# Rescheduling of the opening projection loop: order of the last matmuls on the four accumulators, and placement of the squared-sum activations of x

A Trainium2 kernel in Tile, reviewed for correctness before it was run.

## The reference

~~~python
import math
import jax
import jax.numpy as jnp
from jax import lax
import numpy as np
D_MODEL = 2048
BATCH = 1
SEQ = 256
DEPTH = 1
BLOCK = 128
N_BRANCH = 4
BRANCH_W = D_MODEL // 4
A_HEADS = 4
A_HD = BRANCH_W // (2 * A_HEADS)
B_WIDTH = BRANCH_W
B_BLOCKS = 8
B_CONV = 4
B_C = 8.0
C_HEADS = 4
C_HD = BRANCH_W // C_HEADS
D_HEADS = 8
D_KV = 2
D_GROUP = D_HEADS // D_KV
D_HD = BRANCH_W // D_HEADS
WINDOW = 128
D_FF = -(-8 * D_MODEL // (3 * 256)) * 256
IN_SIZES = (
    2 * A_HEADS * A_HD, 2 * A_HEADS * A_HD, 2 * A_HEADS * A_HD,
    B_WIDTH, B_WIDTH,
    C_HEADS * C_HD, C_HEADS * C_HD, C_HEADS * C_HD, C_HEADS,
    D_HEADS * D_HD, D_KV * D_HD, D_KV * D_HD,
    N_BRANCH * D_MODEL,
)
IN_COLS = sum(IN_SIZES)
RMS_EPS = 1e-6
NEG_INF = -1e30
kernel_name = 'hybrid_gated_diff_rglru_fox_swa_block'
def rms_norm(x, g):
    xf = x.astype(jnp.float32)
    y = xf * lax.rsqrt(jnp.mean(xf * xf, axis=-1, keepdims=True) + RMS_EPS)
    return (y * g.astype(jnp.float32)).astype(x.dtype)
def alibi_slopes(n):
    return jnp.exp2(-8.0 * jnp.arange(1, n + 1, dtype=jnp.float32) / n)
def diff_attention(q, k, v, lam, slopes):
    B, S, H, _, dh = q.shape
    nb = S // BLOCK
    scale = dh ** -0.5
    qb = q.reshape(B, nb, BLOCK, H, 2, dh).transpose(1, 0, 2, 3, 4, 5)
    kpos = jnp.arange(S)
    def one_block(args):
        qblk, i = args
        qpos = i * BLOCK + jnp.arange(BLOCK)
        dist = (qpos[:, None] - kpos[None, :]).astype(jnp.float32)
        logits = jnp.einsum('bqhmd,bshmd->bmhqs', qblk, k).astype(jnp.float32) * scale
        logits = logits - slopes[:, None, None] * dist
        logits = jnp.where(dist >= 0, logits, NEG_INF)
        p = jax.nn.softmax(logits, axis=-1)
        w = p[:, 0] - lam * p[:, 1]
        return jnp.einsum('bhqs,bshe->bqhe', w.astype(v.dtype), v)
    out = lax.map(one_block, (qb, jnp.arange(nb)))
    return out.transpose(1, 0, 2, 3, 4).reshape(B, S, H, 2 * dh)
def rg_lru_branch(xb, gb, conv_w, conv_b, wa, ba, wx, bx, lam):
    B, S, C = xb.shape
    xc = lax.conv_general_dilated(xb, conv_w[:, None, :], window_strides=(1,),
                                  padding=[(B_CONV - 1, 0)],
                                  dimension_numbers=('NWC', 'WIO', 'NWC'),
                                  feature_group_count=C) + conv_b
    xg = xc.reshape(B, S, B_BLOCKS, C // B_BLOCKS)
    r = jax.nn.sigmoid(jnp.einsum('bsnc,ncd->bsnd', xg, wa).reshape(B, S, C) + ba)
    i = jax.nn.sigmoid(jnp.einsum('bsnc,ncd->bsnd', xg, wx).reshape(B, S, C) + bx)
    log_a = -B_C * r.astype(jnp.float32) * jax.nn.softplus(-lam.astype(jnp.float32))
    a = jnp.exp(log_a)
    u = jnp.sqrt(-jnp.expm1(2.0 * log_a)) * (i * xc).astype(jnp.float32)
    def combine(left, right):
        a1, b1 = left
        a2, b2 = right
        return a1 * a2, a2 * b1 + b2
    _, h = lax.associative_scan(combine, (a, u), axis=1)
    return jax.nn.gelu(gb) * h.astype(xb.dtype)
def forgetting_attention(q, k, v, logf):
    B, S, H, dh = q.shape
    nb = S // BLOCK
    scale = dh ** -0.5
    cum = jnp.cumsum(logf, axis=1).transpose(0, 2, 1)
    qb = q.reshape(B, nb, BLOCK, H, dh).transpose(1, 0, 2, 3, 4)
    cqb = cum.reshape(B, H, nb, BLOCK).transpose(2, 0, 1, 3)
    kpos = jnp.arange(S)
    def one_block(args):
        qblk, cq, i = args
        qpos = i * BLOCK + jnp.arange(BLOCK)
        causal = qpos[:, None] >= kpos[None, :]
        logits = jnp.einsum('bqhd,bshd->bhqs', qblk, k).astype(jnp.float32) * scale
        logits = logits + cq[..., None] - cum[:, :, None, :]
        logits = jnp.where(causal, logits, NEG_INF)
        p = jax.nn.softmax(logits, axis=-1)
        return jnp.einsum('bhqs,bshd->bqhd', p.astype(v.dtype), v)
    out = lax.map(one_block, (qb, cqb, jnp.arange(nb)))
    return out.transpose(1, 0, 2, 3, 4).reshape(B, S, H * dh)
def sliding_window_sink_attention(q, k, v, sinks, slopes):
    B, S, KV, G, dh = q.shape
    nb = S // BLOCK
    scale = dh ** -0.5
    pad = ((0, 0), (BLOCK, 0), (0, 0), (0, 0))
    def band(t):
        tp = jnp.pad(t, pad)
        prev = tp[:, :S].reshape(B, nb, BLOCK, KV, dh)
        cur = tp[:, BLOCK:].reshape(B, nb, BLOCK, KV, dh)
        return jnp.concatenate([prev, cur], axis=2)
    kb, vb = band(k), band(v)
    qb = q.reshape(B, nb, BLOCK, KV, G, dh)
    qi = jnp.arange(BLOCK)
    kj = jnp.arange(2 * BLOCK) - BLOCK
    dist = (qi[:, None] - kj[None, :]).astype(jnp.float32)
    key_pos = jnp.arange(nb)[:, None] * BLOCK + kj[None, :]
    valid = ((dist >= 0) & (dist < WINDOW))[None] & (key_pos >= 0)[:, None, :]
    logits = jnp.einsum('bnqkgd,bnskd->bnkgqs', qb, kb).astype(jnp.float32) * scale
    logits = logits - slopes.reshape(KV, G)[:, :, None, None] * dist
    logits = jnp.where(valid[None, :, None, None], logits, NEG_INF)
    sink = sinks.astype(jnp.float32).reshape(KV, G)[None, None, :, :, None, None]
    m = jnp.maximum(jnp.max(logits, axis=-1, keepdims=True), sink)
    e = jnp.exp(logits - m)
    p = e / (jnp.sum(e, axis=-1, keepdims=True) + jnp.exp(sink - m))
    out = jnp.einsum('bnkgqs,bnskd->bnqkgd', p.astype(v.dtype), vb)
    return out.reshape(B, S, KV * G * dh)
def setup_inputs(seed: int = 0) -> dict:
    key = jax.random.key(seed)
    ks = jax.random.split(key, 26)
    f32 = jnp.float32
    def nrm(k, shape, scale):
        return jax.random.normal(k, shape, f32) * scale
    bw = B_WIDTH // B_BLOCKS
    a8 = jax.random.uniform(ks[15], (DEPTH, B_WIDTH), f32, 0.9, 0.999)
    a0 = a8 ** (1.0 / B_C)
    return {
        'x': nrm(ks[0], (BATCH, SEQ, D_MODEL), 1.0),
        'norm_mix': 1.0 + nrm(ks[1], (DEPTH, D_MODEL), 0.02),
        'w_in': nrm(ks[2], (DEPTH, D_MODEL, IN_COLS), D_MODEL ** -0.5),
        'b_gate': nrm(ks[3], (DEPTH, N_BRANCH * D_MODEL), 0.02),
        'diff_lq1': nrm(ks[4], (DEPTH, A_HD), 0.1),
        'diff_lk1': nrm(ks[5], (DEPTH, A_HD), 0.1),
        'diff_lq2': nrm(ks[6], (DEPTH, A_HD), 0.1),
        'diff_lk2': nrm(ks[7], (DEPTH, A_HD), 0.1),
        'diff_subln': 1.0 + nrm(ks[8], (DEPTH, 2 * A_HD), 0.02),
        'lru_conv_w': nrm(ks[9], (DEPTH, B_CONV, B_WIDTH), B_CONV ** -0.5),
        'lru_conv_b': nrm(ks[10], (DEPTH, B_WIDTH), 0.02),
        'lru_wa': nrm(ks[11], (DEPTH, B_BLOCKS, bw, bw), bw ** -0.5),
        'lru_ba': nrm(ks[12], (DEPTH, B_WIDTH), 0.02),
        'lru_wx': nrm(ks[13], (DEPTH, B_BLOCKS, bw, bw), bw ** -0.5),
        'lru_bx': nrm(ks[14], (DEPTH, B_WIDTH), 0.02),
        'lru_lambda': jnp.log(a0) - jnp.log1p(-a0),
        'fox_b_f': 2.0 + nrm(ks[16], (DEPTH, C_HEADS), 0.5),
        'swa_sinks': nrm(ks[17], (DEPTH, D_HEADS), 0.5),
        'w_branch': nrm(ks[18], (DEPTH, N_BRANCH, BRANCH_W, D_MODEL), BRANCH_W ** -0.5),
        'w_out': nrm(ks[19], (DEPTH, D_MODEL, D_MODEL), D_MODEL ** -0.5),
        'norm_ffn': 1.0 + nrm(ks[20], (DEPTH, D_MODEL), 0.02),
        'w_ffn_gate': nrm(ks[21], (DEPTH, D_MODEL, D_FF), D_MODEL ** -0.5),
        'w_ffn_up': nrm(ks[22], (DEPTH, D_MODEL, D_FF), D_MODEL ** -0.5),
        'w_ffn_down': nrm(ks[23], (DEPTH, D_FF, D_MODEL), D_FF ** -0.5),
        'norm_final': 1.0 + nrm(ks[24], (D_MODEL,), 0.02),
    }
def reference(x, norm_mix, w_in, b_gate, diff_lq1, diff_lk1, diff_lq2, diff_lk2, diff_subln,
              lru_conv_w, lru_conv_b, lru_wa, lru_ba, lru_wx, lru_bx, lru_lambda,
              fox_b_f, swa_sinks, w_branch, w_out, norm_ffn, w_ffn_gate, w_ffn_up, w_ffn_down,
              norm_final):
    B, S, _ = x.shape
    slopes_a = alibi_slopes(A_HEADS)
    slopes_d = alibi_slopes(D_HEADS)
    split_points = []
    acc = 0
    for size in IN_SIZES[:-1]:
        acc += size
        split_points.append(acc)
    h = x
    for l in range(DEPTH):
        u = rms_norm(h, norm_mix[l])
        z = u @ w_in[l]
        (aq, ak, av, bxin, bgate, cq, ck, cv, cf, dq, dk, dv, gz) = jnp.split(z, split_points, axis=-1)
        lam_init = 0.8 - 0.6 * math.exp(-0.3 * l)
        lam = (jnp.exp(jnp.sum(diff_lq1[l].astype(jnp.float32) * diff_lk1[l].astype(jnp.float32)))
               - jnp.exp(jnp.sum(diff_lq2[l].astype(jnp.float32) * diff_lk2[l].astype(jnp.float32)))
               + lam_init)
        ya = diff_attention(aq.reshape(B, S, A_HEADS, 2, A_HD), ak.reshape(B, S, A_HEADS, 2, A_HD),
                            av.reshape(B, S, A_HEADS, 2 * A_HD), lam, slopes_a)
        ya = (rms_norm(ya, diff_subln[l]) * (1.0 - lam_init)).reshape(B, S, BRANCH_W)
        yb = rg_lru_branch(bxin, bgate, lru_conv_w[l], lru_conv_b[l], lru_wa[l], lru_ba[l],
                           lru_wx[l], lru_bx[l], lru_lambda[l])
        logf = jax.nn.log_sigmoid((cf + fox_b_f[l]).astype(jnp.float32))
        yc = forgetting_attention(cq.reshape(B, S, C_HEADS, C_HD), ck.reshape(B, S, C_HEADS, C_HD),
                                  cv.reshape(B, S, C_HEADS, C_HD), logf)
        yd = sliding_window_sink_attention(dq.reshape(B, S, D_KV, D_GROUP, D_HD),
                                           dk.reshape(B, S, D_KV, D_HD), dv.reshape(B, S, D_KV, D_HD),
                                           swa_sinks[l], slopes_d)
        gates = jax.nn.sigmoid(gz + b_gate[l]).reshape(B, S, N_BRANCH, D_MODEL)
        branches = (ya, yb, yc, yd)
        mixed = gates[:, :, 0] * (branches[0] @ w_branch[l, 0])
        for n in range(1, N_BRANCH):
            mixed = mixed + gates[:, :, n] * (branches[n] @ w_branch[l, n])
        h = h + mixed @ w_out[l]
        v = rms_norm(h, norm_ffn[l])
        h = h + (jax.nn.silu(v @ w_ffn_gate[l]) * (v @ w_ffn_up[l])) @ w_ffn_down[l]
    return rms_norm(h, norm_final)
_drawn_inputs = setup_inputs
def setup_inputs(seed=0):
    import zlib
    import numpy as np
    out = dict(_drawn_inputs(seed))
    spreads = {}
    factors = {'norm_mix': 2.989,
     'b_gate': 8.0,
     'diff_lk1': 4.223,
     'diff_lq2': 4.431,
     'diff_subln': 19.555,
     'lru_ba': 22.145,
     'lru_bx': 46.198,
     'swa_sinks': 44.648,
     'norm_ffn': 4.325,
     'norm_final': 22.847,
     'lru_conv_b': 4.82}
    for name, (base, spread) in spreads.items():
        noise = np.random.default_rng([zlib.crc32(name.encode()), seed]).standard_normal(out[name].shape)
        drawn = base * np.exp(spread * noise) if base else spread * noise
        out[name] = jnp.asarray(drawn.astype(out[name].dtype))
    for name, factor in factors.items():
        out[name] = (out[name] * factor).astype(out[name].dtype)
    return out
~~~

## The kernel before

This version passed the check below.

Parts that the change does not touch are left out, as marked.

~~~python
from contextlib import ExitStack
import concourse.bass as bass
import concourse.tile as tile
from concourse import mybir
from concourse.masks import make_identity
from concourse._compat import with_exitstack
F32 = mybir.dt.float32
F32R = mybir.dt.float32r
AF = mybir.ActivationFunctionType
ALU = mybir.AluOpType
AX = mybir.AxisListType
P = 128
S = 256
D = 2048
NKT = D // P
DFF = 5632
NFT = DFF // P
NEG = -1.0e30
EPS = 1.0e-6
LAM_INIT = 0.2
C_AQ, C_AK, C_AV, C_BX, C_BG, C_CQ, C_CK, C_CV, C_CF, C_GZ = (
    0, 512, 1024, 1536, 2048, 2560, 3072, 3584, 4096, 4868)
W_CF = 772
# ... lines 24 to 31 left out
):
# ... lines 33 to 41 left out
    const = ctx.enter_context(tc.tile_pool(name="const", bufs=1))
    small = ctx.enter_context(tc.tile_pool(name="small", bufs=2))
    wp = ctx.enter_context(tc.tile_pool(name="wp", bufs=4))
    uv = ctx.enter_context(tc.tile_pool(name="uv", bufs=1))
    ps_acc, ps_tmp = ExitStack(), ExitStack()
    psa = ps_acc.enter_context(tc.tile_pool(name="psa", bufs=2, space=bass.MemoryType.PSUM))
    psb = ps_tmp.enter_context(tc.tile_pool(name="psb", bufs=4, space=bass.MemoryType.PSUM, side="right"))
# ... lines 49 to 59 left out
    def bank():
        if late["psum"] is None:
            return psb.tile([P, 512], F32, tag="ps", name="ps")
        late["turn"] = (late["turn"] + 1) % 4
        return late["psum"].tile([P, 512], F32, tag=f"p{(1, 5, 7, 6)[late['turn']]}", name="ps")
    def rd(t):
        return t.bitcast(F32)
    ident = const.tile([P, P], F32, name="ident")
    pg = const.tile([NKT, P], F32, name="pg")
    nc.scalar.dma_start(pg, norm_mix[0].rearrange("(k p) -> k p", p=P))
    make_identity(nc, ident)
    mhalf = const.tile([P, 8], F32, name="mhalf")
    nc.vector.memset(mhalf, -0.5)
    warm = const.tile([P, 8], F32, name="warm")
    act(warm, mhalf, AF.Square)
    def rsqrt(o, ms, n, scale=None):
        t = ms if scale is None else small.tile([P, n], F32, tag=f"rq_t{n}", name="rq_t")
        y = small.tile([P, n], F32, tag=f"rq_y{n}", name="rq_y")
        z = small.tile([P, n], F32, tag=f"rq_z{n}", name="rq_z")
# ... lines 79 to 85 left out
    def log1p_series(o, e, n):
        t = small.tile([P, n], F32, tag=f"lp_t{n}", name="lp_t")
        z2 = small.tile([P, n], F32, tag=f"lp_z{n}", name="lp_z2")
        acc = small.tile([P, n], F32, tag=f"lp_a{n}", name="lp_a")
# ... lines 90 to 98 left out
    def wpiece(src, nk, n, pin=False):
        raw = wp.tile([P, nk, n], F32, tag="raw", name="raw", bufs=4)
        nc.sync.dma_start(raw, src.rearrange("(k p) n -> p k n", p=P))
        hi = wp.tile([P, nk, n], F32R, tag="whi", name="whi")
        lo = wp.tile([P, nk, n], F32R, tag="wlo", name="wlo")
        ins = (act(hi, raw), tt(lo, raw, rd(hi), ALU.subtract))
        if pin:
            for i in ins:
                tc.keep_in_program_order(i)
        return hi, lo
    def mm3(acc, xh, xl, kt, t, wh, wl, first, last, pin=False):
        a = xh[:, kt, t * P:(t + 1) * P]
        b = xl[:, kt, t * P:(t + 1) * P]
        for x_, w_, st, sp_ in ((a, wh, first, False), (a, wl, False, False), (b, wh, False, last)):
            m = nc.tensor.matmul(acc, x_, w_, start=st, stop=sp_)
            if pin:
                tc.keep_in_program_order(m)
    later = []
    parity = [0]
    def chunk(w, xh, xl, nkt, at=4, tail=0):
        parity[0] ^= 1
        accs = [psa.tile([P, 512], F32, tag=f"acc{parity[0]}", name="acc") for _ in range(2)]
        rest = []
        for k0 in range(0, nkt, 2):
            if k0 == at:
                while later:
                    later.pop(0)()
            hi, lo = wpiece(w[k0 * P:(k0 + 2) * P, :], 2, 512)
            for j in range(2):
                kt = k0 + j
                for t in range(2):
                    if t and kt >= nkt - tail:
                        rest.append((kt, hi[:, j, :], lo[:, j, :]))
                        continue
                    mm3(accs[t], xh, xl, kt, t, hi[:, j, :], lo[:, j, :], kt == 0, kt == nkt - 1,
                        pin=kt >= nkt - tail)
        for kt, h, lo in rest:
            mm3(accs[1], xh, xl, kt, 1, h, lo, kt == 0, kt == nkt - 1, pin=True)
        return accs
    def trans_bank(nat, c0, nblk, pin=False):
        pt = bank()
        for i in range(nblk):
            for t in range(2):
                m = nc.tensor.transpose(pt[:, i * S + t * P:i * S + (t + 1) * P],
                                        nat[:, t, (c0 + i) * P:(c0 + i + 1) * P], ident)
                if pin:
                    tc.keep_in_program_order(m)
        return pt
    def to_T(nat, th, tl, kt0, nblk=4, c0=0, gcol=None, pin=False, also=None, pin_pe=False):
        for i in range(0, nblk, 2):
            pt = trans_bank(nat, c0 + i, 2, pin_pe)
            if gcol is None:
                h = th[:, kt0 + i:kt0 + i + 2, :].rearrange("p a b -> p (a b)")
                lo = tl[:, kt0 + i:kt0 + i + 2, :].rearrange("p a b -> p (a b)")
                act(h, pt)
                tt(lo, pt, rd(h), ALU.subtract)
            else:
                if also is not None and (kt0 + i) // 2 in also[0]:
                    s_i = also[0].index((kt0 + i) // 2)
                    v, w = s_temp()
                    for j in range(2):
                        act(v[:, j, :], pt[:, j * S:(j + 1) * S], scale=gcol(i + j))
                    s_sums(v, also[1][:, s_i], also[2][:, s_i], w)
                for j in range(2):
                    g = gcol(i + j)
                    ins = (act(th[:, kt0 + i + j, :], pt[:, j * S:(j + 1) * S], scale=g),
                           stt(tl[:, kt0 + i + j, :], pt[:, j * S:(j + 1) * S], g,
                               rd(th[:, kt0 + i + j, :]), ALU.mult, ALU.subtract))
                    if pin:
                        for m in ins:
                            tc.keep_in_program_order(m)
# ... lines 170 to 177 left out
    def s_temp(v_too=True):
        e = late["sx"].tile([P, 3, 512], F32, tag="se", name="s_temp", bufs=1)
        return e[:, 0, :].rearrange("p (a b) -> p a b", a=2), e[:, 1, :].rearrange("p (a b) -> p a b", a=4)
    def mm3s(acc, a, w, first, last, pin=False):
        for x_, w_, st, sp_ in ((a[0], w[0], first, False), (a[0], w[1], False, False), (a[1], w[0], False, last)):
            m = nc.tensor.matmul(acc, x_, w_, start=st, stop=sp_)
            if pin:
                tc.keep_in_program_order(m)
    def s_weights(wl, wr, kp):
        sx, nb = late["sx"], late["sx_bufs"]
        rows = slice(kp * 2 * P, (kp + 1) * 2 * P)
        x_ = sx.tile([P, 4, 512], F32, tag="sx", name="sx", bufs=nb)
        nc.sync.dma_start(x_[:, 0:2, :], wr[rows, :].rearrange("(k p) n -> p k n", p=P))
        nc.sync.dma_start(x_[:, 2:4, :], wl[rows, :].rearrange("(k p) n -> p k n", p=P))
        e = sx.tile([P, 3, 512], F32, tag="se", name="se", bufs=1)
        h, lo = (sx.tile([P, 4, 512], F32R, tag=t, name=t, bufs=nb) for t in ("sh", "sl"))
        eh, el = (sx.tile([P, 3, 512], F32R, tag=t, name=t, bufs=nb) for t in ("seh", "sel"))
        tt(e[:, 0, :], x_[:, 0, :], x_[:, 1, :], ALU.add)
        tt(x_[:, 0, :], x_[:, 0, :], x_[:, 2, :], ALU.add)
        tt(e[:, 1, :], x_[:, 0, :], x_[:, 1, :], ALU.add)
        tt(e[:, 2, :], e[:, 1, :], x_[:, 3, :], ALU.add)
        act(h, x_)
        tt(lo, x_, rd(h), ALU.subtract)
        act(eh, e)
        tt(el, e, rd(eh), ALU.subtract)
        t1, r2, l1, l2 = ((h[:, i, :], lo[:, i, :]) for i in range(4))
        t3, t2, t4 = ((eh[:, i, :], el[:, i, :]) for i in range(3))
        return l1, l2, r2, t1, t2, t3, t4
    def run_later():
        while later:
            later.pop(0)()
    def pair(wl, wr, nkp, skps, a_of, upool=None, split=0, quiet=False, at_mid=None, order=None, own=False):
        pq = late["psum"]
        qt = [late["acc"].tile([P, 2, 512], F32, tag=f"q{t}", name=f"q{t}") for t in range(2)]
        q = [[qt[t][:, i, :] for i in range(2)] for t in range(2)]
        p = {}
        ns = len(skps)
        left = {(0, 0): 2 * nkp - ns, (0, 1): 2 * nkp - ns, (1, 0): 2 * nkp - ns, (1, 1): 2 * (nkp - ns),
                1: ns, 5: ns, 6: ns, 7: ns}
        begun = set()
        u = None
        if own:
            left[1, 0], left[1, 1] = left[1, 0] - 2 * split, left[1, 1] - 2 * split
            left[2, 0] = left[2, 1] = 2 * split
            q = q + [[None, None]]
        def go(i, a, w, pin=False):
            left[i] -= 1
            if i in (1, 5, 6, 7) and i not in begun:
                p[i] = pq.tile([P, 512], F32, tag=f"p{i}", name=f"p{i}")
            if i in ((2, 0), (2, 1)) and i not in begun:
                q[2][i[1]] = pq.tile([P, 512], F32, tag=f"p{(1, 5)[i[1]]}", name="last")
            mm3s(q[i[0]][i[1]] if isinstance(i, tuple) else p[i], a, w, i not in begun, left[i] == 0, pin)
            begun.add(i)
        held = []
        for n_kp, kp in enumerate(order or range(nkp)):
            if n_kp == late["at"] and (not skps or min(skps) > n_kp) and not quiet:
                run_later()
            blk, sums = a_of(kp, kp in skps)
            if kp in skps:
                l1, l2, r2, t1, t2, t3, t4 = s_weights(wl, wr, kp)
                go(1, blk(0, 0), l1)
                go(5, sums(0), t1)
                go(7, sums(2), t3)
                go(6, sums(1), t2)
                go((0, 0), blk(1, 0), l2)
                go((0, 1), sums(3), r2)
                go((1, 0), blk(1, 1), t4)
                if kp == max(skps):
                    u = upool.tile([P, 4, 512], F32, tag="u", name="u", bufs=1)
                    act(u[:, 0, :], p[1])
                    tt(u[:, 1, :], u[:, 0, :], p[6], ALU.add)
                    tt(u[:, 2, :], u[:, 1, :], p[7], ALU.add)
                    tt(u[:, 1:4:2, :], p[5].unsqueeze(1).to_broadcast([P, 2, 512]), u[:, 1:3, :], ALU.subtract)
                    if at_mid is not None:
                        at_mid(u)
                    run_later()
                continue
            rows = slice(kp * 2 * P, (kp + 1) * 2 * P)
            ws = [wpiece(w[rows, :], 2, 512) for w in (wl, wr)]
            todo = [((t, i), [(blk(j, t), (ws[i][0][:, j, :], ws[i][1][:, j, :])) for j in range(2)])
                    for t in range(2) for i in range(2)]
            if kp >= nkp - split:
                held.append(todo)
                continue
            for i, prods in todo:
                for a, w in prods:
                    go(i, a, w)
        for n in range(4):
            for todo in held:
                i, prods = todo[n]
                if own and i[0] == 1:
                    i = (2, i[1])
                for a, w in prods:
                    go(i, a, w, pin=True)
        return (qt + [q[2]] if own else qt), u
    def nat_out(nat, dst, name):
        for i in (0, 2):
            pt = trans_bank(nat, i, 2)
            o = nat[:, :, i * P:(i + 2) * P]
            act(o, pt.rearrange("p (a b) -> p a b", a=2))
            d = late["dram"].tile([P, 2 * S], F32, name=f"{name}{i // 2}")
            nc.gpsimd.dma_start(d.rearrange("p (a b) -> p a b", a=2), o)
            dst.append(d)
    def a_tiles(th, tl, kps=(), sh=None, sl=None):
        def of(kp, with_sums):
            def blk(j, t):
                o = slice(t * P, (t + 1) * P)
                return th[:, 2 * kp + j, o], tl[:, 2 * kp + j, o]
            def sums(i):
                n = kps.index(kp)
                return sh[:, n, i, :], sl[:, n, i, :]
            return blk, sums
        return of
    y12 = ExitStack()
    yp = y12.enter_context(tc.tile_pool(name="yp", bufs=1))
    gx = ExitStack()
    gp = gx.enter_context(tc.tile_pool(name="gp", bufs=2, side="right"))
    att = ExitStack()
    ap_ = att.enter_context(tc.tile_pool(name="attn", bufs=1, side="right"))
    uth = uv.tile([P, NKT, S], F32R, tag="th", name="uth")
    utl = uv.tile([P, NKT, S], F32R, tag="tl", name="utl")
    zb = const.tile([P, 512], mybir.dt.bfloat16, name="zb")
    nc.vector.memset(zb, 0.0)
    warm_ps = bank()
    def pe_warm(n):
        for _ in range(n):
            tc.keep_in_program_order(nc.tensor.matmul(warm_ps, zb[:, :P], zb, start=True, stop=True))
    pe_warm(6)
    ptg = bank()
    nc.tensor.transpose(ptg[:, :NKT], pg, ident[:NKT, :NKT])
    gmix = const.tile([P, NKT], F32, name="gmix")
    nc.vector.tensor_copy(gmix, ptg[:, :NKT])
    ss = small.tile([P, 2, 4], F32, name="ss")
    xq_tiles = []
    accd = [psa.tile([P, 512], F32, tag=f"acc{1 - i // 2}", name="acc") for i in range(4)]
    n1 = W_CF - 512
    def x_load(kt):
        if kt % 4 == 0:
            xq_tiles.append(gp.tile([P, 2, 512], F32, tag="gate" if kt % 8 else "mixed", name="xq"))
        c0 = kt % 4 * P
        nc.sync.dma_start(xq_tiles[-1][:, :, c0:c0 + S],
                          x[:, kt * P:(kt + 2) * P].rearrange("(t p) n -> p t n", p=P))
    def x_trans(kt):
        pt = trans_bank(xq_tiles[kt // 4], kt % 4, 1)[:, :S]
        g = gmix[:, kt:kt + 1]
        tc.keep_in_program_order(act(uth[:, kt, :], pt, scale=g))
        tc.keep_in_program_order(stt(utl[:, kt, :], pt, g, rd(uth[:, kt, :]), ALU.mult, ALU.subtract))
    x_load(0)
    x_trans(0)
    pe_warm(3)
    for kt in range(NKT):
        hi, lo = wpiece(w_in[kt * P:(kt + 1) * P, C_CF:C_CF + W_CF], 1, W_CF, pin=True)
        if kt == 1:
            x_load(2)
        elif kt % 2 == 0 and 2 <= kt < NKT - 2:
            x_load(kt + 2)
        if kt < NKT - 1:
            x_trans(kt + 1)
        for t in range(2):
            mm3(accd[t][:, :n1], uth, utl, kt, t, hi[:, 0, :n1], lo[:, 0, :n1], kt == 0, kt == NKT - 1)
        for t in range(2):
            mm3(accd[2 + t], uth, utl, kt, t, hi[:, 0, n1:], lo[:, 0, n1:], kt == 0, kt == NKT - 1)
        if kt % 4 in (1, 2):
            junk = ap_.tile([P, 512], F32, tag="junk", name="junk")
            q, t = kt // 4, kt % 4 - 1
            tc.keep_in_program_order(act(junk, xq_tiles[q][:, t, :], AF.Square, accum_out=ss[:, t, q:q + 1]))
    pr = ap_.tile([P, P], F32, name="pr")
    nc.gpsimd.memset(pr, 0.0)
    nc.gpsimd.dma_start(pr[0:16, :], norm_ffn[0].rearrange("(k p) -> k p", p=P))
    nc.gpsimd.dma_start(pr[16:32, :], lru_conv_w[0].rearrange("k (j p) -> (k j) p", p=P))
    nc.gpsimd.dma_start(pr[32:36, :], lru_conv_b[0].rearrange("(j p) -> j p", p=P))
    nc.gpsimd.dma_start(pr[36:40, :], lru_ba[0].rearrange("(j p) -> j p", p=P))
    nc.gpsimd.dma_start(pr[40:44, :], lru_bx[0].rearrange("(j p) -> j p", p=P))
    nc.gpsimd.dma_start(pr[44:48, :], lru_lambda[0].rearrange("(j p) -> j p", p=P))
    nc.gpsimd.dma_start(pr[48:49, :], diff_subln)
    ptp = bank()
    nc.tensor.transpose(ptp[:, :P], pr, ident)
    prm = const.tile([P, 64], F32, name="prm")
    nc.vector.tensor_copy(prm, ptp[:, :64])
    gffn = prm[:, 0:16]
    gsub = small.tile([P, 1], F32, name="gsub", bufs=1)
    ts(gsub, prm[:, 48:49], 1.0 - LAM_INIT, None, ALU.mult)
    wab = ap_.tile([P, 4, P], F32, name="wab")
    wxb = ap_.tile([P, 4, P], F32, name="wxb")
    for wt, src in ((wab, lru_wa), (wxb, lru_wx)):
        nc.gpsimd.memset(wt, 0.0)
        v = src[0].rearrange("(j two) c d -> two c j d", two=2)
        nc.gpsimd.dma_start(wt[0:64, :, 0:64], v[0])
        nc.gpsimd.dma_start(wt[64:128, :, 64:128], v[1])
    sinks = ap_.tile([P, 8], F32, name="sinks")
    nc.gpsimd.dma_start(sinks, swa_sinks[0].partition_broadcast(P))
    foxb = ap_.tile([P, 4], F32, name="foxb")
    nc.gpsimd.dma_start(foxb, fox_b_f[0].partition_broadcast(P))
    dl = ap_.tile([P, 4, 64], F32, name="dl")
    for i, v in enumerate((diff_lq1, diff_lq2, diff_lk1, diff_lk2)):
        nc.gpsimd.dma_start(dl[:, i, :], v[0].partition_broadcast(P))
    nba = ap_.tile([P, S], F32, name="nba")
    nc.gpsimd.iota(nba, pattern=[[1, S]], base=-P, channel_multiplier=-1,
                   allow_small_or_imprecise_dtypes=True)
    nc.gpsimd.affine_select(out=nba, in_=nba, pattern=[[-1, S]], compare_op=ALU.is_ge,
                            fill=NEG, base=P, channel_multiplier=1)
    nbd = ap_.tile([P, S], F32, name="nbd")
    nc.gpsimd.affine_select(out=nbd, in_=nba, pattern=[[1, S]], compare_op=ALU.is_ge,
                            fill=NEG, base=-1, channel_multiplier=-1)
    cmask = ap_.tile([P, S], F32, name="cmask")
    nc.gpsimd.memset(cmask, 0.0)
    nc.gpsimd.affine_select(out=cmask, in_=cmask, pattern=[[-1, S]], compare_op=ALU.is_ge,
                            fill=NEG, base=P, channel_multiplier=1)
    tri = ap_.tile([P, S], F32, name="tri")
    nc.gpsimd.memset(tri, 1.0)
    nc.gpsimd.affine_select(out=tri, in_=tri, pattern=[[1, S]], compare_op=ALU.is_ge,
                            fill=0.0, base=0, channel_multiplier=-1)
    hmask = ap_.tile([P, 2], F32, name="hmask")
    nc.gpsimd.memset(hmask, 1.0)
    nc.gpsimd.affine_select(out=hmask[:, 0:1], in_=hmask[:, 0:1], pattern=[[0, 1]], compare_op=ALU.is_ge,
                            fill=0.0, base=63, channel_multiplier=-1)
    nc.gpsimd.affine_select(out=hmask[:, 1:2], in_=hmask[:, 1:2], pattern=[[0, 1]], compare_op=ALU.is_ge,
                            fill=0.0, base=-64, channel_multiplier=1)
    ms = small.tile([P, 2], F32, name="ms", bufs=1)
    nc.vector.tensor_reduce(out=ms, in_=ss, axis=AX.X, op=ALU.add)
    rstd = const.tile([P, 2], F32, name="rstd")
    rsqrt(rstd, ms, 2, 1.0 / D)
    rstd8 = const.tile([P, 2], F32, name="rstd8")
    ts(rstd8, rstd, 0.125, None, ALU.mult)
    rstdc = const.tile([P, 2], F32, name="rstdc")
    ts(rstdc, rstd, float(P) ** -0.5, None, ALU.mult)
    def evac_nat(accs, r, tag="nat"):
        t4 = ap_.tile([P, 2, 512], F32, tag=tag, name="nat4", bufs=3 if tag == "nat" else None)
        act(t4[:, 0, :], accs[0], scale=r[:, 0:1])
        ts(t4[:, 1, :], accs[1], r[:, 1:2], None, ALU.mult)
        return t4
    def t4tile(name):
        return ap_.tile([P, 4, S], F32, tag="t4", name=name, bufs=6)
    def qT_of(nat, name):
        qT = t4tile(name)
        for i in (0, 2):
            pt = trans_bank(nat, i, 2)
            act(qT[:, i:i + 2, :].rearrange("p a b -> p (a b)"), pt)
        return qT
    def y_out(yn, n, gcol=None):
        yh = yp.tile([P, 4, S], F32R, tag=f"yh{n}", name="yh")
        yl = yp.tile([P, 4, S], F32R, tag=f"yl{n}", name="yl")
        to_T(yn, yh, yl, 0, gcol=gcol)
        return yh, yl
    def softmax_T(pw, nkt):
        pt = bank()
        for i in range(2):
            for kt in range(nkt):
                nc.tensor.transpose(pt[:, (i * nkt + kt) * P:(i * nkt + kt + 1) * P],
                                    pw[:, i, kt * P:(kt + 1) * P], ident)
        wT = ap_.tile([P, 2, 2 * P], F32, tag="wT", name="wT", bufs=2)
        act(wT[:, :, :nkt * P], pt[:, :2 * nkt * P].rearrange("p (a b) -> p a b", a=2))
        return wT
    cfx = ap_.tile([P, 2, 4], F32, name="cfx")
    dqn = ap_.tile([P, 2, 512], F32, tag="nat", name="dqn", bufs=3)
    dkd = ap_.tile([P, 2, 2, 2, 64], F32, name="dkd")
    dvn = ap_.tile([P, 2, P], F32, name="dvn")
    for t in range(2):
        act(dqn[:, t, 0:256], accd[t][:, 4:260], scale=rstd8[:, t:t + 1])
        stt(cfx[:, t, :], accd[t][:, 0:4], rstd[:, t:t + 1], foxb, ALU.mult, ALU.add)
        ts(dqn[:, t, 256:512], accd[2 + t][:, 0:256], rstd8[:, t:t + 1], None, ALU.mult)
        kk = accd[2 + t][:, 256:384].rearrange("p (g d) -> p g d", g=2)
        for d2 in range(2):
            act(dkd[:, t, :, d2, :], kk, scale=rstd[:, t:t + 1])
        ts(dvn[:, t, :], accd[2 + t][:, 384:512], rstd[:, t:t + 1], None, ALU.mult)
    def branch_D():
        qT = qT_of(dqn, "dqT")
        kp = t4tile("dkp").rearrange("p (g h) s -> p g h s", g=2)
        for g in range(2):
            pt = bank()
            for t in range(2):
                nc.tensor.transpose(pt[:, t * P:(t + 1) * P],
                                    dkd[:, t, g].rearrange("p a b -> p (a b)"), ident)
            act(kp[:, g, 0, :], pt[:, :S], scale=hmask[:, 0:1])
            ts(kp[:, g, 1, :], pt[:, :S], hmask[:, 1:2], None, ALU.mult)
        nsink = ap_.tile([P, 8], F32, name="nsink")
        tc.keep_in_program_order(ts(nsink, sinks, -1.0, None, ALU.mult))
        yn = ap_.tile([P, 2, 512], F32, tag="nat", name="ynD", bufs=3)
        for qb in range(2):
            nk = (qb + 1) * P
            nkt = qb + 1
            bias = nbd if qb else nbd[:, P:S]
            py = bank()
            den = small.tile([P, 8], F32, tag="den", name="den")
            for j in range(4):
                g = j // 2
                pl = bank()
                nc.tensor.matmul(pl[:, :2 * nk], qT[:, j, qb * P:(qb + 1) * P], kp[:, g, :, 0:nk],
                                 start=True, stop=True)
                L = ap_.tile([P, 2, S], F32, tag="L", name="L", bufs=4)[:, :, :nk]
                for hf in range(2):
                    stt(L[:, hf, :], bias, 2.0 ** -(2 * j + hf + 1), pl[:, hf * nk:(hf + 1) * nk],
                        ALU.mult, ALU.add)
                nm = small.tile([P, 2], F32, tag="nm", name="nm")
                nc.vector.tensor_reduce(out=nm, in_=L, axis=AX.X, op=ALU.max, negate=True)
                tt(nm, nm, nsink[:, 2 * j:2 * j + 2], ALU.min)
                sd = small.tile([P, 2], F32, tag="sd", name="sd")
                tt(sd, sinks[:, 2 * j:2 * j + 2], nm, ALU.add)
                act(sd, sd, AF.Exp)
                sm = small.tile([P, 2], F32, tag="sm", name="sm")
# ... lines 478 to 490 left out
    yD = branch_D()
    acc_bx = chunk(w_in[:, C_BX:C_BX + 512], uth, utl, NKT)
    bxn = evac_nat(acc_bx, rstd)
    def to_ch(nat, dst):
# ... lines 495 to 497 left out
    xbp = ap_.tile([P, 4, S + 3], F32, name="xbp")
# ... lines 499 to 506 left out
    sp = small.tile([P, 4], F32, name="sp", bufs=1)
    nl = small.tile([P, 4], F32, name="nl", bufs=1)
# ... lines 509 to 514 left out
    nsp8 = small.tile([P, 4], F32, name="nsp8", bufs=1)
# ... lines 516 to 540 left out
    for j in range(4):
        nc.vector.tensor_tensor_scan(hh[:, j, :], aa[:, j, :], q4[:, j, :], 0.0, ALU.mult, ALU.add)
    acc_bg = chunk(w_in[:, C_BG:C_BG + 512], uth, utl, NKT)
    bgn = evac_nat(acc_bg, rstd)
    gb = t4tile("gb")
# ... lines 546 to 548 left out
    yBh = yp.tile([P, 4, S], F32R, tag="yh1", name="yh")
    yBl = yp.tile([P, 4, S], F32R, tag="yl1", name="yl")
    act(f4(yBh), f4(gb))
    tt(f4(yBl), f4(gb), rd(f4(yBh)), ALU.subtract)
    nlf = small.tile([P, 8], F32, name="nlf", bufs=1)
    cx = cfx.rearrange("p a b -> p (a b)")
    cneg = small.tile([P, 8], F32, name="cneg", bufs=1)
# ... lines 556 to 566 left out
    ncq = small.tile([P, 8], F32, name="ncq", bufs=1)
    nc.vector.tensor_copy(ncq, pcq[:, 0:8])
    acc = chunk(w_in[:, C_CQ:C_CQ + 512], uth, utl, NKT)
    cqT = qT_of(evac_nat(acc, rstdc), "cqT")
    acc = chunk(w_in[:, C_CK:C_CK + 512], uth, utl, NKT)
    ckT = qT_of(evac_nat(acc, rstd), "ckT")
    acc = chunk(w_in[:, C_CV:C_CV + 512], uth, utl, NKT)
    cvn = evac_nat(acc, rstd)
    def branch_C():
        yn = ap_.tile([P, 2, 512], F32, tag="nat", name="ynC", bufs=3)
        for qb in range(2):
# ... lines 578 to 581 left out
            sm = small.tile([P, 4], F32, tag="smc", name="smc")
            for j in range(2):
                L = ap_.tile([P, 2, S], F32, tag="L", name="L", bufs=4)[:, :, :nk]
# ... lines 585 to 595 left out
                nm = small.tile([P, 2], F32, tag="nm", name="nm")
# ... lines 597 to 611 left out
    lamt = small.tile([P, 4], F32, name="lamt", bufs=1)
# ... lines 613 to 616 left out
    ts(lamt[:, 2:3], lamt[:, 2:3], LAM_INIT, None, ALU.subtract)
    acc = chunk(w_in[:, C_AQ:C_AQ + 512], uth, utl, NKT)
    aqT = qT_of(evac_nat(acc, rstd8), "aqT")
    acc = chunk(w_in[:, C_AK:C_AK + 512], uth, utl, NKT)
    akn = evac_nat(acc, rstd)
    akp = [t4tile("akp").rearrange("p (a b) c -> p a b c", a=2) for _ in range(2)]
    for i in (0, 2):
# ... lines 624 to 626 left out
        ts(akp[i // 2][:, :, 1, :], pv, hmask[:, 1:2], None, ALU.mult)
    acc = chunk(w_in[:, C_AV:C_AV + 512], uth, utl, NKT)
    avn = evac_nat(acc, rstd)
    def branch_A():
        yn = ap_.tile([P, 2, 512], F32, tag="nat", name="ynA", bufs=3)
        for qb in range(2):
# ... lines 633 to 636 left out
            sm = small.tile([P, 4, 2], F32, tag="sma", name="sma")
            rc = small.tile([P, 4], F32, tag="rca", name="rca")
            for j in range(2):
                W = ap_.tile([P, 2, S], F32, tag="L", name="W", bufs=4)[:, :, :nk]
                for hf in range(2):
# ... lines 642 to 645 left out
                    L = ap_.tile([P, 2, S], F32, tag="L", name="L", bufs=4)[:, :, :nk]
                    stt(L, bias.unsqueeze(1).to_broadcast([P, 2, nk]), 2.0 ** -(2 * (h + 1)),
                        pl[:, :2 * nk].rearrange("p (a b) -> p a b", a=2), ALU.mult, ALU.add)
                    nm = small.tile([P, 2], F32, tag="nm", name="nm")
# ... lines 650 to 661 left out
            r0 = small.tile([P, 4], F32, tag="r0a", name="r0a")
# ... lines 663 to 665 left out
            sq = ap_.tile([P, 512], F32, tag="junk", name="sqa")
            tt(sq, yn[:, qb, :], yn[:, qb, :], ALU.mult, nc.gpsimd)
            m4 = small.tile([P, 4], F32, tag="m4", name="m4")
# ... lines 669 to 674 left out
    late["dram"] = ctx.enter_context(tc.tile_pool(name="dr", bufs=1, space=bass.MemoryType.DRAM))
# ... lines 676 to 678 left out
    for n, c in ((1, 0), (1, 1), (3, 0), (3, 1)):
        if n == 1:
            mixed_of[c] = gp.tile([P, 2, 512], F32, tag="mixed", name="mixed")
        mixed = mixed_of[c]
        col = n * D + c * 512
        bb = gp.tile([P, 512], F32, tag="bb", name="bb")
        nc.gpsimd.dma_start(bb, b_gate[0, col:col + 512].partition_broadcast(P))
        ag = chunk(w_in[:, C_GZ + col:C_GZ + col + 512], uth, utl, NKT)
        gate = gp.tile([P, 2, 512], F32, tag="gate", name="gate")
        for t in range(2):
# ... lines 689 to 699 left out
    late["psum"] = ctx.enter_context(tc.tile_pool(name="pp", bufs=1, space=bass.MemoryType.PSUM, side="right"))
    late["acc"] = ctx.enter_context(tc.tile_pool(name="pq", bufs=1, space=bass.MemoryType.PSUM))
    s2 = ExitStack()
    GS = (0, 3, 6)
    mp = gx.enter_context(tc.tile_pool(name="mp", bufs=1, side="right"))
    usp = s2.enter_context(tc.tile_pool(name="usp", bufs=1, side="right"))
    ush = usp.tile([P, len(GS), 4, P], F32R, name="ush")
    usl = usp.tile([P, len(GS), 4, P], F32R, name="usl")
    late["sx"], late["sx_bufs"] = s2.enter_context(tc.tile_pool(name="sx2", bufs=1, side="right")), 1
    for i, kp in enumerate(GS):
        v, w = s_temp()
        tt(v, rd(uth[:, 2 * kp:2 * kp + 2, :]), rd(utl[:, 2 * kp:2 * kp + 2, :]), ALU.add)
        s_sums(v, ush[:, i], usl[:, i], w)
    u_of = a_tiles(uth, utl, GS, ush, usl)
    for n, cc in ((2, 0), (0, 0), (1, 1), (3, 1), (2, 1), (0, 1)):
        col = n * D + cc * 1024
        bb = mp.tile([P, 1024], F32, tag="bb2", name="bb2")
        nc.gpsimd.dma_start(bb, b_gate[0, col:col + 1024].partition_broadcast(P))
        col += C_GZ
        q, gate = pair(w_in[:, col:col + 512], w_in[:, col + 512:col + 1024], NKT // 2, GS, u_of, mp,
                       split=1)
        for t in range(2):
# ... lines 722 to 728 left out
        for i in range(2):
            if n == 1:
                mixed_of[2 * cc + i] = gp.tile([P, 2, 512], F32, tag="mixed", name="mixed")
        for t in range(2):
            for i in range(2):
                g, m = gate[:, 2 * t + i, :], mixed_of[2 * cc + i][:, t, :]
                tt(m if n == 1 else g, g, pp[t][:, i, :], ALU.mult)
                if n != 1:
                    tt(m, m, g, ALU.add)
        if n == 0 and cc == 0:
            for c in range(2):
                later.append(lambda c=c: nat_out(mixed_of[c], merged, f"mrg{c}_"))
    s2.close()
    y12.close()
    hp = ctx.enter_context(tc.tile_pool(name="hp", bufs=1))
    hn = hp.tile([P, 2, D], F32, name="hn")
    fp = ctx.enter_context(tc.tile_pool(name="fp", bufs=1))
    FS = (0, 2, 3, 5)
    vsh = fp.tile([P, len(FS), 4, P], F32R, name="vsh")
    vsl = fp.tile([P, len(FS), 4, P], F32R, name="vsl")
    s3 = ExitStack()
    mxp = s3.enter_context(tc.tile_pool(name="mxp", bufs=1, side="right"))
    late["sx"] = mxp
    mt = [[mxp.tile([P, NKT // 2, S], F32R, name=f"m{hl}{half}") for hl in "hl"] for half in (0, 1)]
    vth = uv.tile([P, NKT, S], F32R, tag="th", name="vth")
    vtl = uv.tile([P, NKT, S], F32R, tag="tl", name="vtl")
    ss2 = small.tile([P, 2, 2], F32, name="ss2", bufs=1)
    def m_of(kp, s):
        return a_tiles(*mt[kp // 4])(kp % 4, s)
    for c in (2, 3):
        later.append(lambda c=c: to_T(mixed_of[c], mt[1][0], mt[1][1], 4 * (c - 2), pin_pe=True))
    def m_split(kp, s):
        if kp > 3:
            return m_of(kp, s)
        if kp % 2 == 0:
            late["m"] = gp.tile([P, 2, 512], F32, tag="gate", name="mload")
        v = late["m"][:, kp % 2, :]
        nc.sync.dma_start(v, merged[kp])
        h, lo = (t[:, 2 * kp:2 * kp + 2, :].rearrange("p a b -> p (a b)") for t in mt[0])
        act(h, v)
        tt(lo, v, rd(h), ALU.subtract)
        return m_of(kp, s)
    def sumsq(dst, src, n):
        junk = fp.tile([P, 4, 512], F32, tag="u", name="junk2").rearrange("p a b -> p (a b)")[:, :n]
        act(junk, src, AF.Square, accum_out=dst)
    late["at"] = 2
    for cc in range(2):
        cs = slice(cc * 1024, (cc + 1) * 1024)
        nc.sync.dma_start(hn[:, :, cs], x[:, cs].rearrange("(t p) n -> p t n", p=P))
        q, _ = pair(w_out[:, cc * 1024:cc * 1024 + 512], w_out[:, cc * 1024 + 512:(cc + 1) * 1024], NKT // 2, (),
                    m_of if cc else m_split, split=1)
        for t in range(2):
# ... lines 781 to 783 left out
        for c in (2 * cc, 2 * cc + 1):
            later.append(lambda c=c: to_T(hn[:, :, c * 512:(c + 1) * 512], vth, vtl, 4 * c, also=(FS, vsh, vsl),
                                          gcol=lambda i: gffn[:, 4 * c + i:4 * c + i + 1]))
    s3.close()
    gx.close()
    rstd2 = const.tile([P, 2], F32, name="rstd2")
    ms2 = small.tile([P, 2], F32, name="ms2", bufs=1)
    nc.vector.tensor_reduce(out=ms2, in_=ss2, axis=AX.X, op=ALU.add)
    rsqrt(rstd2, ms2, 2, 1.0 / D)
    sx = ctx.enter_context(tc.tile_pool(name="sxp", bufs=1))
# ... lines 794 to 796 left out
    for f in range(DFF // 512):
        fs = slice(f * 512, (f + 1) * 512)
        q, u = pair(w_fg[:, fs], w_fu[:, fs], NKT // 2, () if f == 0 else FS if f % 2 else (0, 3, 5), v_of, fp, split=1)
        hd = fp.tile([P, 2, 512], F32, tag="hd", name="hd")
        if u is None:
# ... lines 802 to 804 left out
        else:
# ... lines 806 to 809 left out
            tt(hd, u[:, 0:4:2, :], u[:, 1:4:2, :], ALU.mult)
        later.append(lambda hd=hd, f=f: nat_out(hd, hid, f"hid{f}_"))
    ht_first = sx.tile([P, 4, 512], F32, tag="sx", name="ht_first", bufs=2)
    for kp in range(4):
        nc.sync.dma_start(ht_first[:, kp, :], hid[kp])
    fin = uv.tile([P, 2 * D], F32, tag="th", name="fin")
    gfin = fin[:, :D]
    nc.gpsimd.dma_start(gfin, norm_final.partition_broadcast(P))
    ss3 = small.tile([P, 2, 3], F32, name="ss3", bufs=1)
    ah = uv.tile([P, 4, 2, 2 * S], F32R, tag="tl", name="ah")
    DSS = ((3, 6, 9, 12), (0, 4, 7, 10, 13))
    def h_of(cc, kp, with_sums):
        if cc == 0 and kp < 4:
            v = ht_first[:, kp, :]
        else:
            v = fin[:, D + kp % 3 * 512:D + (kp % 3 + 1) * 512]
            nc.sync.dma_start(v, hid[kp])
        if cc == 0 and kp < 2:
            hi, lo = (t[:, kp].rearrange("p a b -> p (a b)") for t in (vsh, vsl))
        else:
            hi, lo = ah[:, kp % 4, 0, :], ah[:, kp % 4, 1, :]
        act(hi, v)
        tt(lo, v, rd(hi), ALU.subtract)
        if with_sums:
            i = (DSS[cc].index(kp) + 2) % len(FS)
            s_sums(v.rearrange("p (a b) -> p a b", a=2), vsh[:, i], vsl[:, i],
                   fin[:, D + 1536:].rearrange("p (a b) -> p a b", a=4))
        def blk(j, t):
            o = slice(j * S + t * P, j * S + (t + 1) * P)
            return hi[:, o], lo[:, o]
        return blk, lambda n: (vsh[:, i, n, :], vsl[:, i, n, :])
    for cc in range(2):
# ... lines 842 to 848 left out
        for t in range(2):
# ... lines 850 to 859 left out
            for i in range(2):
# ... lines 861 to 864 left out
                if i == 0:
                    tt(o, o, gfin[:, cols], ALU.mult, None if t else nc.gpsimd)
                    ms3, r, z, r3, p3 = (small.tile([P, 1], F32, tag=f"r3{k}", name="r3") for k in range(5))
# ... lines 868 to 882 left out
_INS = ['x', 'norm_mix', 'w_in', 'b_gate', 'diff_lq1', 'diff_lk1', 'diff_lq2', 'diff_lk2', 'diff_subln',
# ... lines 884 to 886 left out
_OUTS = [((1, 256, 2048), 'float32')]
def kernel(**inputs):
# ... lines 889 to 895 left out
    for name in _INS:
        a = _np.ascontiguousarray(inputs[name])
        arrays[f"in_{name}_dram"] = a
        args.append(nc.dram_tensor(f"in_{name}_dram", a.shape, _mybir.dt.from_np(a.dtype), kind="ExternalInput").ap())
    for i, (shape, dtype) in enumerate(_OUTS):
        dt = _mybir.dt.from_np(_np.dtype(dtype))
        args.append(nc.dram_tensor(f"out_{i}_dram", shape, dt, kind="ExternalOutput").ap())
# ... lines 903 to 908 left out
~~~

## The change

The first loop projects x onto the 772 columns that start at `C_CF`, while x is still being loaded, transposed and split into high and low parts. The change holds back the wide (512-column) products of the second-last trip until the narrow products of the last trip are issued, and pins the tail. The narrow accumulators then finish earlier and their evacuation can overlap the remaining wide products. The eight squared-sum activations for the RMS norm move to the trips in `SQ_AT`, so that the statistics are complete before the end of the loop.

~~~diff
--- before.py
+++ after.py
@@ -323,8 +323,10 @@
         tc.keep_in_program_order(act(uth[:, kt, :], pt, scale=g))
         tc.keep_in_program_order(stt(utl[:, kt, :], pt, g, rd(uth[:, kt, :]), ALU.mult, ALU.subtract))
     x_load(0)
     x_trans(0)
+    SQ_AT = (1, 2, 5, 6, 8, 9, 11, 12)
+    wide = []
     pe_warm(3)
     for kt in range(NKT):
         hi, lo = wpiece(w_in[kt * P:(kt + 1) * P, C_CF:C_CF + W_CF], 1, W_CF, pin=True)
         if kt == 1:
@@ -333,14 +335,18 @@
             x_load(kt + 2)
         if kt < NKT - 1:
             x_trans(kt + 1)
         for t in range(2):
-            mm3(accd[t][:, :n1], uth, utl, kt, t, hi[:, 0, :n1], lo[:, 0, :n1], kt == 0, kt == NKT - 1)
-        for t in range(2):
-            mm3(accd[2 + t], uth, utl, kt, t, hi[:, 0, n1:], lo[:, 0, n1:], kt == 0, kt == NKT - 1)
-        if kt % 4 in (1, 2):
+            mm3(accd[t][:, :n1], uth, utl, kt, t, hi[:, 0, :n1], lo[:, 0, :n1], kt == 0, kt == NKT - 1,
+                pin=kt >= NKT - 2)
+        wide.append((kt, hi[:, 0, n1:], lo[:, 0, n1:]))
+        while wide and kt != NKT - 2:
+            k, h, l_ = wide.pop(0)
+            for t in range(2):
+                mm3(accd[2 + t], uth, utl, k, t, h, l_, k == 0, k == NKT - 1, pin=k >= NKT - 2)
+        if kt in SQ_AT:
             junk = ap_.tile([P, 512], F32, tag="junk", name="junk")
-            q, t = kt // 4, kt % 4 - 1
+            q, t = divmod(SQ_AT.index(kt), 2)
             tc.keep_in_program_order(act(junk, xq_tiles[q][:, t, :], AF.Square, accum_out=ss[:, t, q:q + 1]))
     pr = ap_.tile([P, P], F32, name="pr")
     nc.gpsimd.memset(pr, 0.0)
     nc.gpsimd.dma_start(pr[0:16, :], norm_ffn[0].rearrange("(k p) -> k p", p=P))
~~~

## The check

The check is the build for the chip, then a run in the instruction-level simulator with its race detector on. The run must end, and the outputs must be finite and agree with the reference within bounds. The ways it can end:

A. it passes
B. a data race: two accesses to the same memory (SBUF, PSUM or DRAM) that nothing orders, a PSUM bank conflict among them
C. a semaphore race: a wait that different increments can meet, or an increment or clear that is not ordered with a wait and can change what the wait sees
D. deadlock or hang: instructions wait on each other for ever, whether the build finds the cycle, the simulator stops, or the run times out
E. NaN or inf turns up in an output or on the way
F. wrong values: finite, but they differ from the reference by more than the check allows
G. a read of memory that was never written or still holds another tile's data, or an access out of bounds
H. the build refuses the kernel: no space, an operand or instruction that the hardware rules do not allow, or a check of the builder such as low-precision accumulation
I. the chip stops the program with an error

## The review, before the run

**Deferred wide products.** `wide` gets one entry per trip. It is drained at once on every trip except kt = 14; trip 15 drains 14 and then 15. Each of the 16 products is issued once, in ascending order. `k == 0` gives `start` and `k == NKT - 1` gives `stop`, both taken from the popped `k`, so the flags are right. The `while` ends because each pass pops.

**Weight slots.** `whi` and `wlo` have four slots. Holding trip 14 until trip 15 keeps two alive, and nothing asks for a fifth. Trip 15's `wpiece` needs the slot of trip 11, whose products were issued long before. There is no slot cycle.

**Pins.** The pinned PE sequence is narrow 14, narrow 15, wide 14, wide 15. Its inputs are the splits of trips 14 and 15, whose pinned ACT and DVE work comes earlier in the code and needs none of those matmuls. The unpinned transposes for kt = 15 are written at trip 14, before narrow 15. No wait points backwards.

**PSUM.** The four `accd` tiles are two tags of two buffers, as before. Narrow and wide groups have separate tiles of one bank each. The skill's PSUM page says `first_mm` clears accumulate bits across its bank, so separate banks keep interleaved groups safe.

**x tiles.** The four `xq` tiles alternate between `mixed` and `gate`, two slots each, so none is recycled inside the loop. `junk` has one slot and is only written.

**Squares against loads.** This is the place that deserves the least trust. Each square reads a whole 512-column row: `xq_tiles[q][:, t, :]`. One `x_load` fills only 256 columns, so a quarter needs two loads. By `x_load(kt + 2)` on even trips 2 to 12, plus `x_load(2)` at trip 1, the quarters are complete at these trips:
- q = 0: `x_load(0)` before the loop and `x_load(2)` at trip 1. The squares are at 1 and 2, after the load in code order. Safe.
- q = 1: `x_load(4)` at trip 2 and `x_load(6)` at trip 4. The squares are at 5 and 6. Safe.
- q = 2: `x_load(8)` at trip 6 and `x_load(10)` at trip 8. The squares are at 8 and 9, and the load precedes the square within trip 8. Safe.
- q = 3: `x_load(12)` at trip 10 and `x_load(14)` at trip 12. The squares are at **11** and 12.

At kt = 11, `divmod(SQ_AT.index(11), 2)` is `divmod(6, 2)`, or (3, 0). The tile exists, because trip 10 appended it, but only columns 0:256 are written. Columns 256:512 are written by `x_load(14)` one trip later. The old code squared this quarter at trips 13 and 14, after that load.

Tile takes dependencies from code order. It therefore makes the later DMA wait for this read, and scheduling cannot put the load first. The square also carries `keep_in_program_order`.

The slot is the second `gate` buffer of `gp`, and no visible code writes it before this tile. The read meets 256 never-written columns on every partition, which the simulator holds as NaN.

If the read itself were let through, `ss[:, 0, 3]` would be NaN, and then `ms`, `rstd[:, 0]` and every quantity scaled for the first 128 rows. Trip 12 (t = 1) is sound because `x_load(14)` is issued earlier in that trip.

The access is ordered, so this is not a race. The root is a read of unwritten memory. NaN on the way is the other form in which the check could report it.

Chances: A 3%, B 1%, C 1%, D 2%, E 29%, F 2%, G 60%, H 1%, I 1%.

Forecast: G

## The result

The version read memory that it had not written, or went out of bounds.

~~~text
RuntimeError: Attempt to read data for sbuf tensor xq_378 (id: 57) accessed memory that's partially uninitialized
~~~

## The repair

A later version passed the same check. Against the failing version:

~~~diff
--- before.py
+++ after.py
@@ -318,19 +318,19 @@
         nc.sync.dma_start(xq_tiles[-1][:, :, c0:c0 + S],
                           x[:, kt * P:(kt + 2) * P].rearrange("(t p) n -> p t n", p=P))
     def x_trans(kt):
         pt = trans_bank(xq_tiles[kt // 4], kt % 4, 1)[:, :S]
         g = gmix[:, kt:kt + 1]
         tc.keep_in_program_order(act(uth[:, kt, :], pt, scale=g))
         tc.keep_in_program_order(stt(utl[:, kt, :], pt, g, rd(uth[:, kt, :]), ALU.mult, ALU.subtract))
     x_load(0)
     x_trans(0)
-    SQ_AT = (1, 2, 5, 6, 8, 9, 11, 12)
+    SQ_AT = (1, 2, 5, 6, 9, 10, 12, 13)
     wide = []
     pe_warm(3)
     for kt in range(NKT):
         hi, lo = wpiece(w_in[kt * P:(kt + 1) * P, C_CF:C_CF + W_CF], 1, W_CF, pin=True)
         if kt == 1:
             x_load(2)
         elif kt % 2 == 0 and 2 <= kt < NKT - 2:
             x_load(kt + 2)
         if kt < NKT - 1:
~~~

## Why

The fault is in `SQ_AT = (1, 2, 5, 6, 8, 9, 11, 12)`, read together with the load schedule that the change left alone.

`x_load(kt)` fills 256 columns of a 512-column `xq` tile. It opens a new tile when `kt % 4 == 0`, and `c0 = kt % 4 * P` gives column 0 or 256. A quarter is complete only after two loads.

For the last quarter the two loads are `x_load(12)`, issued at trip 10 by `x_load(kt + 2)`, and `x_load(14)`, issued at trip 12. The first appends tile 3 and writes columns 0:256. The second writes columns 256:512.

At trip 11 the test `if kt in SQ_AT` holds. `SQ_AT.index(11)` is 6, so `divmod(6, 2)` gives q = 3, t = 0. The activation then reads all 512 columns of `xq_tiles[q][:, t, :]`. Columns 256:512 have no writer earlier in the code.

Tile builds dependencies in code order. This read therefore cannot wait for `x_load(14)`; that load must instead wait for the read. The simulator stopped at an `xq` tensor whose accessed memory was `partially uninitialized`, which fits a row half of which had been loaded.

The other seven squares come after both loads of their quarter. The closest cases are trips 1, 8 and 12. Each issues the second load of its quarter (`x_load(2)`, `x_load(10)`, `x_load(14)`) earlier in the same trip, so the square waits on that DMA. The transposes read one 128-column block that is already loaded: `x_trans(12)`, issued at trip 11, touches columns 0:128, and `x_trans(14)` is issued at trip 13.

The version before the change used `kt % 4 in (1, 2)`. That put the last quarter's squares at trips 13 and 14, both after `x_load(14)`.

The repair changes one line, to `SQ_AT = (1, 2, 5, 6, 9, 10, 12, 13)`. The entry that cures the fault is the seventh, 11 to 12. At trip 12 `x_load(14)` comes before the square in the code, so the read depends on the data it needs. This removes the early read itself and does more than satisfy the check.

The eighth entry, 12 to 13, follows from the form of the loop. A trip issues at most one square, so once t = 0 takes trip 12, t = 1 needs another trip.

The move of the third quarter from 8, 9 to 9, 10 is not needed for initialisation by the order of the code. Keeping it at 8, 9, as in `(1, 2, 5, 6, 8, 9, 12, 13)`, would be the smaller repair. That was not run.

The deferred `wide` products, the new `pin=` arguments and the `divmod` form are untouched by the repair, and the repaired version passed with them. They have no part in this failure.

The message names neither the instruction nor the trip, and it does not tie `xq_378` to a quarter. That link comes from counting the loads, and no run tested the seventh entry alone.

## On a chip

Very probably yes: by code order the activation reads columns 256:512 before `x_load(14)` fills them, so `ss[:, 0, 3]` would take in the squares of whatever the slot held there. `rstd[:, 0]`, and with it the scaling of the first 128 rows, would then be wrong with nothing in the kernel to report it. This rests on the code; what those bytes would hold on a chip is not shown.

## The review in hindsight

The review was right in letter and cause. The deciding step was to note that "Each square reads a whole 512-column row" while "One `x_load` fills only 256 columns", and then to list the trip at which each quarter becomes complete beside the trip at which it is squared. That table left trip 11, with q = 3 and t = 0, as the only square ahead of its second load.

It also settled the direction of the dependency. With the read first in code, Tile makes the later DMA wait, so the case is an ordered read of unwritten bytes and not a race. The word `partially` in the tool text agrees with its count of 256 written and 256 unwritten columns.

It called the squares at trips 8 and 9 safe. The repair moves them as well, but no run contradicts that finding, and the order of `x_load(10)` before the square within trip 8 supports it.

## What to carry to other kernels

When a consumer is moved to an earlier loop trip, list for each tile the trip of its last producing load beside the trip of each reader, and compare the full width read with the width each load writes. A tile that exists may be only half filled. A dependency tracker that works in code order cannot save a read placed before its load: it makes the load wait instead. Check the last group of such a table by itself, since here only one of eight entries was early.
